# A change to a kernel

A Trainium2 kernel in Tile. Each change is traced through the code before it is run; then its result is given, and at the end why.

## The inputs

From the reference program:

~~~python
D_MODEL = 2048
BATCH = 1
SEQ = 256
DEPTH = 2
CONV_DIM = D_MODEL // 2
CONV_WIDTH = 31
NSA_HEADS = 16
NSA_HEAD_DIM = 64
NSA_KV_HEADS = 4
NSA_GROUP = NSA_HEADS // NSA_KV_HEADS
N_BRANCH = 3
CMP_LEN = 32
CMP_STRIDE = 16
CMP_HIDDEN = 2 * NSA_HEAD_DIM
SEL_LEN = 64
SEL_TOPK = 16
WINDOW = 512
Q_BLOCK = 128
FORCE_BONUS = 1e3
NEG_INF = -1e30
POOL_WINDOWS = (2, 4, 8, 16)
POOL_GROUPS = len(POOL_WINDOWS)
POOL_DIM = D_MODEL // POOL_GROUPS
D_FF = 4 * D_MODEL
EPS = 1e-6
Q_COLS = NSA_HEADS * NSA_HEAD_DIM
KV_COLS = NSA_KV_HEADS * NSA_HEAD_DIM
GATE_COLS = NSA_HEADS * N_BRANCH
IN_COLS = 2 * CONV_DIM + Q_COLS + 2 * N_BRANCH * KV_COLS + GATE_COLS
N_EVEN = (DEPTH + 1) // 2
N_ODD = DEPTH // 2
kernel_name = "hybrid_conv_nsa_pool_block"
_drawn_inputs = setup_inputs
def setup_inputs(seed: int = 0) -> dict:
    key = jax.random.key(seed)
    ks = jax.random.split(key, 24)
    nrm = lambda k, shape, s: jax.random.normal(k, shape, jnp.float32) * s
    dh = NSA_HEAD_DIM
    return {
        "x": nrm(ks[0], (BATCH, SEQ, D_MODEL), 1.0),
        "mix_norm": 1.0 + nrm(ks[1], (DEPTH, D_MODEL), 0.02),
        "mlp_norm": 1.0 + nrm(ks[2], (DEPTH, D_MODEL), 0.02),
        "w_mlp_in": nrm(ks[3], (DEPTH, D_MODEL, D_FF), D_MODEL ** -0.5),
        "w_mlp_out": nrm(ks[4], (DEPTH, D_FF, D_MODEL), D_FF ** -0.5),
        "w_in": nrm(ks[5], (N_EVEN, D_MODEL, IN_COLS), D_MODEL ** -0.5),
        "w_out": nrm(ks[6], (N_EVEN, D_MODEL, D_MODEL), D_MODEL ** -0.5),
        "conv_w": nrm(ks[7], (N_EVEN, CONV_WIDTH, CONV_DIM), CONV_WIDTH ** -0.5),
        "conv_b": nrm(ks[8], (N_EVEN, CONV_DIM), 0.01),
        "conv_ln_g": 1.0 + nrm(ks[9], (N_EVEN, CONV_DIM), 0.02),
        "conv_ln_b": nrm(ks[10], (N_EVEN, CONV_DIM), 0.01),
        "cmp_pos_k": nrm(ks[11], (N_EVEN, CMP_LEN, dh), 0.1),
        "cmp_pos_v": nrm(ks[12], (N_EVEN, CMP_LEN, dh), 0.1),
        "cmp_k_w1": nrm(ks[13], (N_EVEN, CMP_LEN * dh, CMP_HIDDEN), (CMP_LEN * dh) ** -0.5),
        "cmp_k_w2": nrm(ks[14], (N_EVEN, CMP_HIDDEN, dh), CMP_HIDDEN ** -0.5),
        "cmp_v_w1": nrm(ks[15], (N_EVEN, CMP_LEN * dh, CMP_HIDDEN), (CMP_LEN * dh) ** -0.5),
        "cmp_v_w2": nrm(ks[16], (N_EVEN, CMP_HIDDEN, dh), CMP_HIDDEN ** -0.5),
        "pool_w": nrm(ks[17], (N_ODD, POOL_GROUPS, POOL_DIM, POOL_DIM), POOL_DIM ** -0.5),
        "pool_scale": 1.0 + nrm(ks[18], (N_ODD, D_MODEL), 0.02),
        "final_norm": 1.0 + nrm(ks[19], (D_MODEL,), 0.02),
    }
def setup_inputs(seed=0):
    import zlib
    import numpy as np
    out = dict(_drawn_inputs(seed))
    spreads = {}
    factors = {'mix_norm': 3.814,
     'conv_b': 20.045,
     'conv_ln_g': 22.73,
     'conv_ln_b': 52.198,
     'cmp_pos_k': 8.0,
     'pool_scale': 17.466,
     'final_norm': 8.496,
     'mlp_norm': 7.187,
     'cmp_pos_v': 7.582}
    for name, (base, spread) in spreads.items():
        noise = np.random.default_rng([zlib.crc32(name.encode()), seed]).standard_normal(out[name].shape)
        drawn = base * np.exp(spread * noise) if base else spread * noise
        out[name] = __import__('jax').numpy.asarray(drawn.astype(out[name].dtype))
    for name, factor in factors.items():
        out[name] = (out[name] * factor).astype(out[name].dtype)
    return out
~~~

## The kernel

This version passes the check below. Parts that the changes do not touch are left out, as marked.

~~~python
from contextlib import ExitStack
import numpy as np
import concourse.bass as bass
import concourse.tile as tile
from concourse import mybir
from concourse._compat import with_exitstack
F32 = mybir.dt.float32
F32R = mybir.dt.float32r
AF = mybir.ActivationFunctionType
ALU = mybir.AluOpType
AX = mybir.AxisListType.X
PSUM = bass.MemoryType.PSUM
P = 128
S = 256
D = 2048
FF = 8192
KT = D // P
CONV = 1024
CW = 31
HEADS = 16
DH = 64
NCMP = 15
EPS = 1e-6
NEG = -1e30
AHEAD_DMA = 2
AHEAD_SPLIT = 2
RAW_BUFS = 3
PLAIN = 4
WARM = 2
RHO, SLACK, CATCH_UP = 1.0, 1.0, 1.0
W_BUFS = 3
LAST_TAP = (1, 0)
DENSE = 8
O_ORDER = ((0, 0), (1, 0), (0, 1), (1, 1), (2, 0), (2, 1), (3, 0), (3, 1))
V_MIX0, V_MIX1, V_MLP0, V_MLP1, V_CB, V_LNG, V_LNB, V_PK, V_PV, V_PS, V_GF = 0, 16, 32, 48, 64, 72, 80, 88, 104, 120, 136
POOL_W = (2, 4, 8, 16)
class Meter:
    def __init__(self, engine):
        self.engine, self.t = engine, 0.0
    def __getattr__(self, name):
        fn = getattr(self.engine, name)
        def call(*args, **kw):
            n = max(int(np.prod(x.shape[1:])) for x in args if hasattr(x, "shape"))
            self.t += 0.06 + n / 960 + (0.06 if name == "scalar_tensor_tensor" else 0)
            return fn(*args, **kw)
        return call
class Weights:
    def __init__(self, nc, vector, pool, src, n):
        self.vector = vector
        self.nc, self.pool, self.src, self.n = nc, pool, src, n
        self.raw, self.parts = {}, {}
        self.loaded = self.split = self.used = 0
        self.done, self.cut, self.lead, self.work, self.hold = 0.0, 2, 0, self.pieces(), True
    def load(self, pieces=1):
        t = self.pool.tile([P, D], F32, tag="raw", bufs=RAW_BUFS, name="wraw")
        u, n = self.loaded, D // pieces
        self.raw[u] = t
        self.loaded += 1
        for i in range(pieces):
            self.nc.sync.dma_start(t[:, i * n:(i + 1) * n], self.src[u, :, i * n:(i + 1) * n])
            yield
    def load_to(self, k):
        while self.loaded <= min(k, self.n - 1):
            for _ in self.load():
                pass
    def pieces(self):
        nc = self.nc
        while self.split < self.n:
            if self.split >= PLAIN:
                raw = self.raw.pop(self.split)
                hi = self.pool.tile([P, D], F32R, tag="whi", bufs=W_BUFS, name="whi")
                lo = self.pool.tile([P, D], F32R, tag="wlo", bufs=W_BUFS, name="wlo")
                self.parts[self.split] = (hi, lo)
                cut = self.cut
                for h in range(cut):
                    c = slice(h * (D // cut), (h + 1) * (D // cut))
                    nc.scalar.activation(hi[:, c], raw[:, c], AF.Copy)
                    self.done = (h + 0.5) / cut
# ... lines 79 to 86 left out
    def advance(self, k):
        while not self.hold and self.split < self.n and self.split + self.done < k:
            next(self.work)
    def quarter(self, q):
        self.advance(self.used + AHEAD_SPLIT - 1 + (q + 1) / 4)
    def next(self, k=4):
        u = self.used
        self.used += 1
        self.load_to(u + AHEAD_SPLIT + AHEAD_DMA)
        self.advance(u + AHEAD_SPLIT + self.lead)
        parts = (self.raw.pop(u),) if u < PLAIN else self.parts.pop(u)
        return [t.rearrange("p (k f) -> p k f", k=k) for t in parts]
@with_exitstack
def trunk(ctx: ExitStack, tc: tile.TileContext, a: dict, out: bass.AP, dump: dict | None = None):
# ... lines 101 to 103 left out
    const = ctx.enter_context(tc.tile_pool(name="const", bufs=1, side="left"))
    wpool = ctx.enter_context(tc.tile_pool(name="wpool", bufs=1, side="left"))
    act = ctx.enter_context(tc.tile_pool(name="act", bufs=1, side="left"))
    vector = Meter(nc.vector)
    pe = [0.0]
    def mm(out, w, x, **kw):
        n = int(np.prod(x.shape[1:]))
        pe[0] += max(4 * n / 2400, 0.214) if x.dtype == F32 else max(n / 2400 + 0.0025, 0.107)
        nc.tensor.matmul(out, w, x, **kw)
    W = Weights(nc, vector, wpool, a["ws"], a["ws"].shape[0])
    xraw = act.tile([P, KT, S], F32, tag="xr", bufs=1, name="xraw")
    vec = const.tile([P, a["vec"].shape[1]], F32, name="vec")
# ... lines 116 to 124 left out
    ident = const.tile([P, P], F32, name="ident")
    nc.scalar.dma_start(ident, a["ident"])
    identr = const.tile([P, P], F32R, name="identr")
    neg_half = const.tile([P, 2], F32, name="neg_half")
    vector.memset(neg_half, -0.5)
    nc.scalar.activation(const.tile([P, 2], F32, name="table"), neg_half, AF.Square)
    onesm = const.tile([P, P], F32, name="onesm")
    vector.memset(onesm, 1.0 / CONV)
    def rms(ss, scale=1.0 / D):
        ms = const.tile([P, 2], F32, tag="ms", bufs=2, name="ms")
        vector.tensor_scalar(ms, ss, scale, EPS, op0=ALU.mult, op1=ALU.add)
        r = const.tile([P, 2], F32, tag="r", bufs=2, name="r")
        nc.gpsimd.tensor_tensor(r, ms, neg_half, op=ALU.pow)
        return r
    def transpose(out, src):
        n = src.shape[0]
        pe[0] += 0.218
        nc.tensor.transpose(out, src, ident[0:n, 0:n])
    def split_evac(hi, lo, src):
        nc.scalar.activation(hi, src, AF.Copy)
        vector.tensor_sub(lo, src, hi.bitcast(F32))
    xT = [None] * 4
    x = None
    def split_x_tiles(dts, g0):
        for dt in dts:
            if dt % 4 == 0:
                xT[dt // 4] = act.tile([P, 4, 512], F32R, tag="xT", bufs=4, name="xT")
            nc.scalar.activation(xT[dt // 4][:, dt % 4, 0:256], x[:, dt], AF.Copy, scale=vec[:, g0 + dt:g0 + dt + 1])
        for dt in dts:
            t = xT[dt // 4][:, dt % 4]
            vector.scalar_tensor_tensor(t[:, 256:512], x[:, dt], vec[:, g0 + dt:g0 + dt + 1], t[:, 0:256].bitcast(F32),
                                        op0=ALU.mult, op1=ALU.subtract)
    with ExitStack() as mx:
        mix = mx.enter_context(tc.tile_pool(name="mix", bufs=1, side="right", reuse_waits="tile"))
        ps1 = mx.enter_context(ExitStack())
        ps = ps1.enter_context(tc.tile_pool(name="ps1", bufs=1, space=PSUM, reuse_waits="tile"))
        def acc1(n=256, dt=F32):
            return ps.tile([P, 512], dt, tag="acc", bufs=8, name="acc")[:, 0:n]
        zeros = mix.tile([P, 512], F32, tag="p", bufs=3, name="zeros")
        vector.memset(zeros, 0.0)
        for _ in range(WARM):
            mm(acc1(512), onesm, zeros, start=True, stop=True)
        def token_sum(src, out):
            for tok in range(2):
                mm(out[:, tok:tok + 1], src[:, tok * P:(tok + 1) * P], onesm[:, 0:1], start=(tok == 0), stop=True,
                   skip_group_check=True)
        def to_rows(src, t, out):
            for tok in range(2):
                transpose(t[:, tok * P:(tok + 1) * P], src[:, tok:tok + 1].to_broadcast([P, P]))
            nc.scalar.activation(out, t, AF.Copy)
        x32 = [mix.tile([P, 8, S], F32, tag="q8", bufs=2, name="x32") for _ in range(2)]
        sqt = mix.tile([P, 2, 4, S], F32, tag="e8", bufs=1, name="sq", padded_shape=[P, 2, 5, S])
# ... lines 177 to 188 left out
        r0 = const.tile([P, 2], F32, name="r0")
        rbc = mix.tile([P, S], F32, name="rbc")
        pss = acc1(2)
        def start_steps():
            yield lambda: (token_sum(sq[0][:, 0], pss), vector.tensor_copy(r0, rms(pss, CONV / D)))
            yield lambda: (to_rows(r0, acc1(), rbc), split_x())
        def split_x():
            lo = []
            for j in range(4):
# ... lines 198 to 200 left out
                t = act.tile([P, 4, 512], F32R, tag="xT", bufs=4, name="xT")
# ... lines 202 to 208 left out
        cw = const.tile([P, 8, CW], F32, name="cw")
        nc.scalar.dma_start(cw, a["cw"])
        conv = None
        steps = [lambda: None] * 2 + list(start_steps())
        def pump(all=False):
            nonlocal conv
            vector.t = max(vector.t, RHO * pe[0] + SLACK - CATCH_UP)
            while conv is not None and (all or vector.t < RHO * pe[0] + SLACK):
                what = next(conv, "end")
                if what == "end":
                    conv = None
                elif what == "wait":
                    return
        def beside(q):
            W.quarter(q)
            pump()
            if steps:
                steps.pop(0)()
        ln_steps = []
        def unit_cols(*accs):
            ws = [W.next(16) for _ in accs]
            for u in range(4):
                X = xT[u]
                for acc, w in zip(accs, ws):
                    for k in range(4):
                        kk_ = 4 * u + k
                        st, sp = kk_ == 0, kk_ == 15
                        if len(w) == 1:
                            mm(acc, w[0][:, kk_], x32[kk_ // 8][:, kk_ % 8], start=st, stop=sp)
                        else:
                            hi, lo = w
                            mm(acc, hi[:, kk_], X[:, k, 0:256], start=st, stop=False)
# ... lines 241 to 243 left out
        def mm3_toks(acc, X, k, hi, lo, tok, first, last):
            xh, xl = X[:, k, tok * P:(tok + 1) * P], X[:, k, 256 + tok * P:256 + (tok + 1) * P]
            mm(acc, xh, hi, start=first, stop=False)
            mm(acc, xh, lo, start=False, stop=False)
            mm(acc, xl, hi, start=False, stop=last)
        csum = mix.tile([P, S], F32, name="csum")
        def conv_ops():
            for c0 in range(0, 8, 2):
                while c0 + 1 >= conv_ready:
                    yield "wait"
                for j in range(CW):
                    for ct in (c0, c0 + 1):
                        o, w = cacc[:, ct], cw[:, ct, j:j + 1]
                        if j == 0:
                            vector.tensor_scalar(o, cin[:, ct, 0:256], w, vec[:, V_CB + ct:V_CB + ct + 1],
                                                    op0=ALU.mult, op1=ALU.add)
                        else:
                            vector.scalar_tensor_tensor(o, cin[:, ct, j:j + 256], w, o, op0=ALU.mult, op1=ALU.add)
                        yield
                if c0 == 0:
                    vector.tensor_add(csum, cacc[:, 0], cacc[:, 1])
                else:
                    for ct in (c0, c0 + 1):
                        vector.tensor_add(csum, csum, cacc[:, ct])
                        yield
        conv = conv_ops()
        def glu(g, late_g, a, late_a, out):
            sg = mix.tile([P, 256], F32, tag="row", bufs=4, name="sg")
            if late_g:
                vector.tensor_mul(sg, g, rbc)
            nc.scalar.activation(sg, sg if late_g else g, AF.Sigmoid)
            if late_a:
                vector.tensor_mul(sg, sg, rbc)
            vector.tensor_mul(out, a, sg)
# ... lines 278 to 280 left out
        for ct in range(1, 8):
# ... lines 282 to 284 left out
            if ct == 1:
                ctile = act.tile([P, 8 * 286 + 8 * 256], F32, tag="xr", bufs=1, name="ctile")
                cin = ctile[:, 0:8 * 286].rearrange("p (c t) -> p c t", c=8)
                cacc = ctile[:, 8 * 286:].rearrange("p (c t) -> p c t", c=8)
                nc.gpsimd.memset(cin[:, :, 0:30], 0.0)
                glu(g0, True, a0, True, cin[:, 0, 30:286])
            unit_cols(a_)
            glu(g, late[0], a_, late[1], cin[:, ct, 30:286])
            conv_ready = ct + 1
        w1 = []
        for i in range(2):
            t = mix.tile([P, KT, P], F32, tag="q8", bufs=2, name="w1")
            nc.gpsimd.dma_start(t, a["cmp_w1"][i])
            w1.append(t)
        w2 = const.tile([P, 2, P], F32, name="w2")
        nc.gpsimd.dma_start(w2, a["cmp_w2"])
        wgl = []
        for i in range(2):
            t = mix.tile([P, 512], F32, tag="tt", bufs=3, name="wgl")[:, 0:384]
            nc.gpsimd.dma_start(t, a["wgl"][:, i * 384:(i + 1) * 384])
            wgl.append(t.rearrange("p (k f) -> p k f", k=8))
        kk = mix.tile([P, 2, 5, 256], F32, tag="e8", bufs=1, name="kk")
        nc.gpsimd.memset(kk[:, :, 4], 0.0)
        for pr, v0 in enumerate((V_PK, V_PV)):
            nc.scalar.activation(kk[:, pr, 4, 0:32:2], vec[:, v0:v0 + 16], AF.Copy)
        for pr in range(2):
# ... lines 311 to 317 left out
        kk2 = mix.tile([P, 2, 2, 2, 256], F32R, name="kk2")
        klo = mix.tile([P, 2, 2, 256], F32R, name="klo")
        v = mix.tile([P, 2, 2, 256], F32, name="v")
        def keys_values(br):
            for i in range(2):
                acc = acc1()
                unit_cols(acc)
                hi = mix.tile([P, 256], F32R, tag="row", bufs=4, name="khi")
# ... lines 326 to 330 left out
            for u in range(2):
                hi, lo = W.next(8)
                for tok in range(2):
                    for k in range(8):
                        mm3_toks(accs[tok], xT[2 * u + k // 4], k % 4, hi[:, k], lo[:, k], tok,
                                 u == 0 and k == 0, u == 1 and k == 7)
                        if k % 4 == 3:
                            beside(2 * tok + k // 4)
            for tok in range(2):
                nc.scalar.activation(v[:, br, tok], accs[tok], AF.Copy)
        hid = mix.tile([P, 2, 4, 16], F32, name="hid")
        wg = [None]
        def hidden_steps(i):
            pc = []
            def product(k0):
                if k0 == 0:
                    pc.append(acc1(75))
                for k in range(k0, k0 + 4):
                    mm(pc[0], w1[i][:, k], kk[:, i, :, 2 * k:2 * k + 225:16], start=(k == 0), stop=(k == KT - 1))
            def silu():
                pb = const.tile([P, 1], F32, tag="pb", bufs=2, name="pb")
                vector.tensor_copy(pb, pc[0][:, 60:61])
                hz = const.tile([P, 4, 15], F32, tag="hz", bufs=2, name="hz")
                vector.tensor_scalar(hz.rearrange("p g n -> p (g n)"), pc[0][:, 0:60], pb, None, op0=ALU.add)
                hs = const.tile([P, 4, 15], F32, tag="hs", bufs=2, name="hs")
                nc.scalar.activation(hs, hz, AF.Sigmoid)
                nc.gpsimd.memset(hid[:, i, :, 15:16], 0.0)
                vector.tensor_mul(hid[:, i, :, 0:15], hz, hs)
            return [lambda k0=k0: product(k0) for k0 in range(0, KT, 4)] + [silu]
        def split_gates():
            w = mix.tile([P, KT, P], F32R, tag="q8", bufs=2, name="wg")
            wg[0] = w
            for i in range(2):
                k = slice(8 * i, 8 * i + 8)
                nc.scalar.activation(w[:, k, 48:64], wgl[i][:, :, 0:16], AF.Copy, scale=0.0)
                split_evac(w[:, k, 0:48], w[:, k, 64:112], wgl[i])
        kcT = mix.tile([P, 2, 2, 2, 16], F32R, name="kcT")
        vb = mix.tile([P, 4, 4, 64], F32, name="vb")
        def cmp_keys():
            pc = acc1(64)
            mm(pc, w2[:, 0], hid[:, 0].rearrange("p g n -> p (g n)"), start=True, stop=True)
            kc = pc.rearrange("p (m h n) -> p m h n", m=2, h=2)
            nc.scalar.activation(kcT[:, :, :, 0], kc, AF.Copy)
            nc.scalar.activation(kcT[:, :, :, 1], kc, AF.Copy, scale=0.0)
            for half in range(2):
                b = slice(64 * half, 64 * half + 64)
                vector.tensor_sub(kcT[b, :, half, 1], kc[b, :, half], kcT[b, :, half, 0].bitcast(F32))
        hv = mix.tile([P, 4, 4, 32], F32, tag="p", bufs=3, name="hv")
        nc.gpsimd.memset(hv, 0.0)
        nc.gpsimd.memset(vb, 0.0)
        def cmp_vals():
            for r in range(4):
                nc.scalar.activation(hv[:, :, r, 0:16], hid[:, 1], AF.Copy)
        def cmp_vals2():
            pc = acc1()
            for g in range(4):
                mm(pc[:, g * 64:(g + 1) * 64], hv[:, g].rearrange("p r n -> p (r n)"), w2[:, 1, 0:64],
                   start=True, stop=True)
            for r in range(4):
                nc.scalar.activation(vb[32 * r:32 * r + 32, :, r], pc[32 * r:32 * r + 32].rearrange(
                    "p (g d) -> p g d", g=4), AF.Copy)
        nop = lambda: None
        steps += [nop, nop] + hidden_steps(0) + hidden_steps(1) + [split_gates, cmp_keys,
                                                                   cmp_vals, nop, nop, cmp_vals2]
        keys_values(0)
        keys_values(1)
        assert not steps
        gates = mix.tile([P, 2, HEADS, 3], F32, name="gates")
        pg = acc1()[0:112]
        for k in range(KT):
            X, w = xT[k // 4], wg[0][:, k]
            mm(pg, w[:, 0:112], X[:, k % 4, 0:256], start=(k == 0), stop=False, skip_group_check=True)
            mm(pg[0:64], w[:, 0:64], X[:, k % 4, 256:512], start=False, stop=(k == KT - 1), skip_group_check=True)
        pump()
        gT = mix.tile([P, 256], F32, tag="row", bufs=4, name="gT")
        nc.scalar.activation(gT[0:112], pg, AF.Copy)
        pgt = [None]
        def gates_1():
            pgt = bank("T")[:, 0:224].rearrange("p (t c) -> p t c", t=2)
            for tok in range(2):
                transpose(pgt[:, tok], gT[0:112, tok * P:(tok + 1) * P])
            g = gates.rearrange("p t h b -> p t (h b)")
            nc.scalar.activation(g, pgt[:, :, 64:112], AF.Copy)
            vector.tensor_add(g, g, pgt[:, :, 0:48])
            nc.scalar.activation(g, g, AF.Sigmoid)
        masks = const.tile([P, P + 33], F32, name="masks")
        nc.gpsimd.dma_start(masks, a["masks"])
        cmaskr = const.tile([P, P], F32R, name="cmaskr")
# ... lines 419 to 423 left out
        ps = ps2.enter_context(tc.tile_pool(name="ps2", bufs=1, space=PSUM, reuse_waits="tile"))
        o_tok = mix.tile([P, 2, 1024], F32, tag="e8", bufs=1, name="o_tok")
        qT, Pt, Tt, SM, PV, PC, PP, ab = {}, {}, {}, {}, {}, {}, {}, {}
        def bank(tag, dt=F32):
            return ps.tile([P, 512], dt, tag=tag, bufs=2, name=tag)
        def of_step(s):
            return s // 4, s // 2 % 2, 1 - s % 2
        def scores(s):
            j, half, tok = of_step(s)
            n = P * (tok + 1)
            b = slice(64 * half, 64 * half + 64)
            S_ = bank("S")[:, 0:2 * n].rearrange("p (b k) -> p b k", b=2)
            q = qT[j][:, half, tok * P:(tok + 1) * P]
            mm(S_, q, kk2[:, j // 4, half, :, 0:n], start=True, stop=False)
            mm(S_, q[b], klo[b, j // 4, :, 0:n], start=False, stop=False)
            mm(S_[:, :, n - P:n], identr, cmaskr[:, None].to_broadcast([P, 2, P]), start=False, stop=True)
            if s % 4 == 0:
                SM[j] = const.tile([P, 2, 2, 2], F32, tag="sums", bufs=4, name="sums")
            nb = const.tile([P, 2], F32, tag="nb", bufs=3, name="nb")
            p = mix.tile([P, 2, n], F32, tag="p", bufs=3, name="p", padded_shape=[P, 2, 256])
            vector.tensor_reduce(nb, S_, axis=AX, op=ALU.max, negate=True)
            def exps():
                for br in range(2):
                    nc.scalar.activation(p[:, br], S_[:, br], AF.Exp, bias=nb[:, br:br + 1],
                                         accum_out=SM[j][:, tok, half, br:br + 1])
                return p
            Pt[s] = exps
        def transpose_p(s):
            n = 2 * (of_step(s)[2] + 1)
            p = Pt.pop(s).rearrange("p b (k q) -> p (b k) q", q=P)
            t = bank("T")
            for i in range(n):
                transpose(t[:, i * P:(i + 1) * P], p[:, i])
            def evac():
                tt = mix.tile([P, n, P], F32, tag="tt", bufs=3, name="tt", padded_shape=[P, 4, P])
                nc.scalar.activation(tt.rearrange("p b q -> p (b q)"), t[:, 0:n * P], AF.Copy)
                return tt
            Tt[s] = evac
        def transposed():
            for s in Tt:
                if callable(Tt[s]):
                    Tt[s] = Tt[s]()
        def values(s):
            j, half, tok = of_step(s)
            g = 2 * (j // 4) + half
            if s % 4 == 0:
                PV[j] = bank("PV").rearrange("p (t h b d) -> p t h b d", t=2, h=2, b=2)
            tt = Tt.pop(s)
            nk = tok + 1
            for br in range(2):
                for kb in range(nk):
                    mm(PV[j][:, tok, half, br], tt[:, br * nk + kb], v[:, br, kb, g * 64:(g + 1) * 64],
                       start=(s % 4 == 0 and br == 0 and kb == 0), stop=(kb == nk - 1), skip_group_check=True)
        def o_view(m, r):
            return o_tok[:, :, m * 512:(m + 1) * 512].rearrange("p t (h r d) -> p t h r d", h=2, r=4)[:, :, :, r]
        def combine(j):
            m, r = divmod(j, 4)
            w = const.tile([P, 2, 2, 2], F32, tag="w", bufs=2, name="w")
            vector.reciprocal(w, SM.pop(j))
            vector.tensor_mul(w, w, gates[:, :, 8 * m + r:8 * m + r + 5:4, 1:3])
            tmp = mix.tile([P, 2, 2, 2, 64], F32, tag="ln", bufs=3, name="cmb")
            vector.tensor_tensor(tmp.rearrange("p t h b d -> p (t h b) d"),
                                    PV.pop(j).rearrange("p t h b d -> p (t h b) d"),
                                    w.rearrange("p t h b -> p (t h b)")[:, :, None].to_broadcast([P, 8, 64]),
                                    op=ALU.mult)
            vector.tensor_add(o_view(m, r), tmp[:, :, :, 0], tmp[:, :, :, 1])
        def step(s):
            def run():
                transposed()
                if 0 <= s - 1 < 32:
                    Pt[s - 1] = Pt[s - 1]()
                if 0 <= s - 2 < 32:
                    transpose_p(s - 2)
                if s < 32:
                    scores(s)
                if 0 <= s - 4 < 32:
                    values(s - 4)
                if s >= 8 and s % 4 == 0:
                    combine((s - 8) // 4)
            return run
        def cmp_scores(j):
            m, r = divmod(j, 4)
            transposed()
            sc = (ab.pop(j)[:, 256:384] if j < 7 else bank("T")[:, 0:128]).rearrange("p (t h i n) -> p t h i n", t=2, h=2, i=2)
            for tok in range(2):
                for half in range(2):
                    mm(sc[:, tok, half], qT[j][:, half, tok * P:(tok + 1) * P], kcT[:, m, half],
                       start=(tok == 0 and half == 0), stop=True, skip_group_check=True)
            if r == 0:
                PC[m] = mix.tile([P, 2, 2, 4, 16], F32, tag="scm", bufs=1, name="scm")
            lo = const.tile([P, 2, 2, 16], F32, tag="sclo", bufs=2, name="sclo")
            nc.scalar.activation(lo, sc[:, :, :, 1], AF.Copy)
            pc = PC[m][:, :, :, r]
            vector.tensor_add(pc, sc[:, :, :, 0], lo)
            vector.tensor_add(pc, pc, madd[:, :, None].to_broadcast([P, 2, 2, 16]))
        def cmp_exp(m):
            PP[m] = mix.tile([P, 2, 2, 4, 32], F32, tag="pp", bufs=1, name="pp")
            nc.gpsimd.memset(PP[m], 0.0)
            cm = const.tile([P, 16], F32, tag="cm", bufs=2, name="cm")
            s3 = PC[m].rearrange("p t h r n -> p (t h r) n")
            vector.tensor_reduce(cm, s3, axis=AX, op=ALU.max)
            vector.tensor_tensor(s3, s3, cm[:, :, None].to_broadcast([P, 16, 16]), op=ALU.subtract)
            nc.scalar.activation(s3, s3, AF.Exp)
        def cmp_weigh(m):
            s3 = PC[m].rearrange("p t h r n -> p (t h r) n")
            sm = const.tile([P, 2, 2, 4], F32, tag="csm", bufs=2, name="csm")
            sm3 = sm.rearrange("p t h r -> p (t h r)")
            vector.tensor_reduce(sm3, s3, axis=AX, op=ALU.add)
            vector.reciprocal(sm3, sm3)
            for half in range(2):
                g = 2 * m + half
                vector.tensor_mul(sm[:, :, half], sm[:, :, half], gates[:, :, 4 * g:4 * g + 4, 0])
            vector.tensor_scalar(sm[:, 0], sm[:, 0], valid, None, op0=ALU.mult)
            pp = PP[m]
            vector.tensor_tensor(pp.rearrange("p t h r n -> p (t h r) n")[:, :, 0:16], s3,
                                    sm3[:, :, None].to_broadcast([P, 16, 16]), op=ALU.mult)
            PC[m] = pp
        def cmp_transpose(m):
            transposed()
            t = bank("T")
            for tok in range(2):
                for half in range(2):
                    i = 2 * tok + half
                    transpose(t[:, i * P:(i + 1) * P], PC[m][:, tok, half].rearrange("p r n -> p (r n)"))
            pcT = mix.tile([P, 2, 2, P], F32, tag="ln", bufs=3, name="pcT")
            nc.scalar.activation(pcT.rearrange("p t g q -> p (t g q)"), t, AF.Copy)
            PC[m] = pcT
        def cmp_values(m):
            transposed()
            for half in range(2):
                g = 2 * m + half
                pv = bank("T")
                for tok in range(2):
                    mm(pv[:, tok * 256:(tok + 1) * 256], PC[m][:, tok, half], vb[:, g].rearrange("p r d -> p (r d)"),
                       start=(tok == 0), stop=True, skip_group_check=True)
                o = o_tok[:, :, g * 256:(g + 1) * 256]
                vector.tensor_add(o, o, pv.rearrange("p (t d) -> p t d", t=2))
        yc = [None, None]
        ln = {}
        def ln_mean():
            transposed()
            pm = bank("T")[:, 0:256]
            mm(pm, onesm, csum, start=True, stop=True)
            ln["mean"] = mix.tile([P, 256], F32, tag="row", bufs=4, name="mean")
            nc.scalar.activation(ln["mean"], pm, AF.Copy)
        def pair(i):
            return cacc[:, 2 * i:2 * i + 2]
        def ln_center(i):
            vector.tensor_tensor(pair(i), pair(i), ln["mean"][:, None].to_broadcast([P, 2, 256]), op=ALU.subtract)
        def ln_square(i):
            ln[i] = mix.tile([P, 2, 256], F32, tag="ln", bufs=3, name="sq")
            nc.scalar.activation(ln[i], pair(i), AF.Square)
        def ln_add(i):
            sq = ln.pop(i)
            if i == 0:
                vector.tensor_add(csum, sq[:, 0], sq[:, 1])
            else:
                for k in range(2):
                    vector.tensor_add(csum, csum, sq[:, k])
        def ln_var():
            transposed()
            pv = bank("T")[:, 0:2]
            token_sum(csum, pv)
            ln["rstd"] = rms(pv, 1.0)
        def ln_rows():
            transposed()
            out = mix.tile([P, 256], F32, tag="row", bufs=4, name="rstd")
            to_rows(ln["rstd"], bank("T")[:, 0:256], out)
            ln["rstd"] = out
        def ln_scale(i):
            for ct in (2 * i, 2 * i + 1):
                vector.scalar_tensor_tensor(cacc[:, ct], cacc[:, ct], vec[:, V_LNG + ct:V_LNG + ct + 1],
                                               ln["rstd"], op0=ALU.mult, op1=ALU.mult)
        def bias(ct):
            return vec[:, V_LNB + ct:V_LNB + ct + 1]
        def ln_sigmoid(i):
            ln[i] = mix.tile([P, 2, 256], F32, tag="ln", bufs=3, name="lsg")
            for k in range(2):
                ct = 2 * i + k
                nc.scalar.activation(ln[i][:, k], cacc[:, ct], AF.Sigmoid, bias=bias(ct))
        def ln_swish(i):
            sg = ln.pop(i)
            for k in range(2):
                ct = 2 * i + k
                vector.scalar_tensor_tensor(cacc[:, ct], cacc[:, ct], bias(ct), sg[:, k], op0=ALU.add, op1=ALU.mult)
        def y_part(i, h):
            if i % 2 == 0 and yc[i // 2] is None:
                yc[i // 2] = mix.tile([P, 4, 512], F32R, tag="q8", bufs=2, name="yc")
            return yc[i // 2][:, 2 * (i % 2):2 * (i % 2) + 2, 256 * h:256 * h + 256]
        def ln_hi(i):
            nc.scalar.activation(y_part(i, 0), pair(i), AF.Copy)
        def ln_lo(i):
            vector.tensor_sub(y_part(i, 1), pair(i), y_part(i, 0).bitcast(F32))
        def pipelined(*stages):
            return [both(*[one(f, t - k) for k, f in enumerate(stages) if 0 <= t - k < 4])
                    for t in range(3 + len(stages))]
        both = lambda *fns: lambda: [f() for f in fns]
        one = lambda f, *a_: lambda: f(*a_)
        ln_steps = [ln_mean, nop] + pipelined(ln_center, ln_square, ln_add)
        ln_steps += [ln_var, nop, nop, ln_rows, nop] + pipelined(ln_scale, ln_sigmoid, ln_swish, ln_hi, ln_lo)
        yo = []
        def o_transposed(m, b):
            if not yo:
                yo.extend(act.tile([P, 4, 512], F32R, tag="xT", bufs=4, name="yo") for _ in range(2))
            transposed()
            tp = bank("T")
            for d2 in range(2):
                dt = 4 * m + 2 * b + d2
                for tok in range(2):
                    transpose(tp[:, d2 * 256 + tok * P:d2 * 256 + (tok + 1) * P], o_tok[:, tok, dt * P:(dt + 1) * P])
            split_evac(yo[m][:, 2 * b:2 * b + 2, 0:256], yo[m][:, 2 * b:2 * b + 2, 256:512],
                       tp.rearrange("p (d t) -> p d t", d=2))
        W.cut = 4
        steps += [gates_1]
        for j in range(8):
            if j == 7:
                steps[2] = both(steps[2], one(o_transposed, 0, 0))
                steps[3] = both(steps[3], one(o_transposed, 0, 1))
            qT[j] = mix.tile([P, 2, 256], F32R, tag="q", bufs=2, name="q")
            ab[j] = bank("acc")
            acc = ab[j][:, 0:256]
            unit_cols(acc)
            for h in range(2):
                b = slice(64 * h, 64 * h + 64)
                nc.scalar.activation(qT[j][b, h], acc[b], AF.Copy, scale=DH ** -0.5)
            for h in range(2):
                b, o = slice(64 * h, 64 * h + 64), slice(64 - 64 * h, 128 - 64 * h)
                vector.scalar_tensor_tensor(qT[j][o, h], acc[b], DH ** -0.5, qT[j][b, h].bitcast(F32),
                                               op0=ALU.mult, op1=ALU.subtract)
            new = [step(4 * j + i) for i in range(4)]
            new[1] = both(new[1], one(cmp_scores, j))
            if j == 7:
                new += [step(s) for s in range(32, 37)]
            m = j // 4
            if j % 4 == 3:
                new[2] = both(new[2], one(cmp_exp, m))
                new[3] = both(new[3], one(cmp_weigh, m))
            if j == 4:
                new[2] = both(new[2], one(cmp_transpose, 0))
            if j == 5:
                new[1] = both(new[1], one(cmp_values, 0))
            if j == 7:
                new[6] = both(new[6], one(cmp_transpose, 1))
                new[8] = both(new[8], one(cmp_values, 1))
            if j == 0:
                new.insert(0, nop)
            steps += new
        xt = [None] * 4
        def load_x(i, n, tag, bufs):
            t = (act if tag == "xT" else mix).tile([P, n, S], F32, tag=tag, bufs=bufs, name="xt",
                                                   padded_shape=[P, 8, S])
            nc.sync.dma_start(t, a["xT"][:, 4 * i:4 * i + n])
            for q in range(n // 4):
                xt[i + q] = t[:, 4 * q:4 * q + 4]
        load_x(0, 8, "xT", 4)
        load_x(2, 4, "xT", 4)
        def o_half():
            if ln_steps and conv is None:
                ln_steps.pop(0)()
            for _ in range(2 if len(steps) > DENSE else 1):
                if steps:
                    steps.pop(0)()
            pump()
        def out_unit(acc, Y, u, between, done):
            hi, lo = W.next()
            order = [(k, i) for k in range(4) for i in range(2)] if u == 0 else [(k, i) for i in range(2) for k in range(4)]
            for n, (k, i) in enumerate(order):
                X = Y[:, k]
                for ft in range(2):
                    o, f = acc[i][:, ft], slice((2 * i + ft) * P, (2 * i + ft + 1) * P)
                    mm(o, hi[:, k, f], X[:, 0:256], start=(u == 0 and k == 0 and ft == 0), stop=False,
                       skip_group_check=True)
                    mm(o, hi[:, k, f], X[:, 256:512], start=False, stop=False, skip_group_check=True)
                    mm(o, lo[:, k, f], X[:, 0:256], start=False, stop=(u == 1 and k == 3), skip_group_check=True)
                if u == 1 and k == 3:
                    done(i)
                if n % 2:
                    W.quarter(n // 2)
                    between()
        accs = {}
        for dc, u in O_ORDER:
            if (dc, u) == (1, 0):
                while len(steps) > 4:
                    steps.pop(0)()
            if u == 0:
                accs[dc] = [bank("S" if dc % 2 else "acc").rearrange("p (f t) -> p f t", f=2) for _ in range(2)]
            if u == 1 and dc == 0:
                while steps:
                    steps.pop(0)()
                o_transposed(1, 0)
                o_transposed(1, 1)
                load_x(3, 4, "e8", 1)
            def add(i):
                d = xt[dc][:, 2 * i:2 * i + 2]
                vector.tensor_add(d, d, accs[dc][i])
            out_unit(accs[dc], yo[u], u, o_half, add)
            if (dc, u) == LAST_TAP:
                pump(all=True)
        while len(ln_steps) > 2:
            ln_steps.pop(0)()
        if "cacc" in dump:
            nc.sync.dma_start(dump["cacc"], cacc)
        if "o_tok" in dump:
            nc.sync.dma_start(dump["o_tok"], o_tok)
        ps2.close()
        ps = ctx.enter_context(tc.tile_pool(name="ps3", bufs=1, space=PSUM, reuse_waits="tile"))
        def bank3():
            return ps.tile([P, 512], F32, tag="acc", bufs=8, name="acc")
        x = act.tile([P, KT, S], F32, tag="xr", bufs=1, name="x")
        for dc, u in O_ORDER:
            if u == 0:
                accs[dc] = [bank3().rearrange("p (f t) -> p f t", f=2) for _ in range(2)]
            def finish(i):
                dt = 4 * dc + 2 * i
                vector.tensor_add(x[:, dt:dt + 2], xt[dc][:, 2 * i:2 * i + 2], accs[dc][i])
                split_x_tiles((dt, dt + 1), V_MLP0)
            out_unit(accs[dc], yc[u], u, lambda: ln_steps and ln_steps.pop(0)(), finish)
        if "x1" in dump:
            nc.sync.dma_start(dump["x1"], x)
    W.lead, W.cut = 1, 2
    mlp = ctx.enter_context(tc.tile_pool(name="mlp", bufs=1, side="right", reuse_waits="tile"))
    def add_squares(dt, ssq, add=True):
        if dt == 0:
            nc.scalar.activation(ssq, x[:, dt], AF.Square)
        else:
            j = mlp.tile([P, 256], F32, tag="sq", bufs=2, name="sq")
            nc.scalar.activation(j, x[:, dt], AF.Square)
            if add:
                vector.tensor_add(ssq, ssq, j)
            return j
    def ssq_tile():
        return mlp.tile([P, 256], F32, tag="ssq", bufs=2, name="ssq")
    def unit_wide(acc, X):
        hi, lo = W.next(16)
        for k in range(16):
            Xk = X[k // 4][:, k % 4]
            if k < 15:
                mm(acc, hi[:, k], Xk, start=(k == 0), stop=False)
            mm(acc[:, 0:256], lo[:, k], Xk[:, 0:256], start=False, stop=False)
        mm(acc, hi[:, 15], Xk, start=False, stop=True)
    def both_halves(acc):
        b = mlp.tile([P, 256], F32, tag="b", bufs=3, name="b")
        nc.scalar.activation(b, acc[:, 256:512], AF.Copy)
        t = mlp.tile([P, 256], F32, tag="t", bufs=3, name="t")
        vector.tensor_add(t, acc[:, 0:256], b)
        return t
    def hidden(acc, h):
        t = both_halves(acc)
        vector.scalar_tensor_tensor(t, t, 0.0, t, op0=ALU.max, op1=ALU.mult)
        split_evac(h[:, 0:256], h[:, 256:512], t)
    def h_tile():
        return mlp.tile([P, 4, 512], F32R, tag="h", bufs=5, name="h")
    def first_hidden(out):
        accs = [bank3() for _ in range(4)]
        for u in range(4):
            hi, lo = W.next()
            for ft in range(4):
                f = slice(ft * P, (ft + 1) * P)
                for k in range(4):
                    X = xT[u][:, k]
                    last = u == 3 and k == 3
                    if not last:
                        mm(accs[ft], hi[:, k, f], X, start=(u == 0 and k == 0), stop=False)
                    mm(accs[ft][:, 0:256], lo[:, k, f], X[:, 0:256], start=False, stop=False)
                    if last:
                        mm(accs[ft], hi[:, k, f], X, start=False, stop=True)
                if last:
                    hidden(accs[ft], out[:, ft])
            yield
    def run_mlp(after, first=None):
        ssq = ssq_tile()
        r2 = mlp.tile([P, 256], F32, tag="r2", bufs=2, name="r2")
        for c in range(4):
            hT = []
            for ft in range(16):
                if ft % 4 == 0:
                    hT.append(h_tile())
                if c == 0 and ft < 4:
                    if ft == 0:
                        for _ in first_hidden(hT[0]) if first is None else first(hT):
                            pass
                    continue
                acc = bank3()
                unit_wide(acc, xT)
                hidden(acc, hT[-1][:, ft % 4])
                if c == 0 and 4 <= ft < 12:
                    add_squares(2 * ft - 8, ssq)
                    add_squares(2 * ft - 7, ssq)
                if c == 0 and ft == 14:
                    pr = bank3()[:, 0:256]
                    mm(pr, onesm, ssq, start=True, stop=True)
                    vector.tensor_scalar(r2, pr, CONV / D, EPS, op0=ALU.mult, op1=ALU.add)
                    vector.reciprocal(r2, r2)
            for dt in range(16):
                acc = bank3()
                if c == 3 and dt == 15:
                    hi, lo = W.next(16)
                    acc = acc[:, 0:256]
                    for k in range(16):
                        X = hT[k // 4][:, k % 4]
# ... lines 824 to 826 left out
                    t = mlp.tile([P, 256], F32, tag="t", bufs=3, name="t")
                    vector.tensor_mul(t, acc, r2)
                else:
                    unit_wide(acc, hT)
                    t = both_halves(acc)
# ... lines 832 to 835 left out
    def factor(parts):
        pss = bank3()[:, 0:2]
        for i, ssq in enumerate(parts):
            for tok in range(2):
                mm(pss[:, tok:tok + 1], ssq[:, tok * P:(tok + 1) * P], onesm[:, 0:1], start=(i == 0 and tok == 0),
                   stop=True, skip_group_check=True)
        return rms(pss, CONV / D)
    pm = mlp.tile([P, 2, 4, 256], F32R, name="pm")
    def load_pm(i):
        pmf = mlp.tile([P, 4, 256], F32, tag="z", bufs=4, name="pmf")
        nc.scalar.dma_start(pmf.rearrange("p g t -> p (g t)"), a["pm"][:, i * 1024:(i + 1) * 1024])
        return lambda: nc.scalar.activation(pm[:, i], pmf, AF.Copy)
    pm_parts = [load_pm(i) for i in range(2)]
    first_cols = mlp.tile([P, 4, 15], F32, name="first_cols")
    nc.scalar.dma_start(first_cols.rearrange("p g t -> p (g t)"), a["first_cols"].to_broadcast([P, 60]))
    psw = mlp.tile([P, KT], F32, name="psw")
# ... lines 852 to 855 left out
    def after0(dt):
        split_x_tiles((dt,), V_MIX1)
        add_squares(dt, ssq1)
        if pm_parts:
            pm_parts.pop()()
# ... lines 861 to 863 left out
    def pool_project(gi):
        hi, lo = W.next()
        acc = [bank3() for _ in range(2)]
        X = xT[gi]
        for k in range(4):
            for tok in range(2):
                xh, xl = (X[:, k, i * 256 + tok * P:i * 256 + (tok + 1) * P] for i in range(2))
                mm(acc[tok], xh, hi[:, k], start=(k == 0), stop=False)
                mm(acc[tok], xh, lo[:, k], start=False, stop=False)
                mm(acc[tok], xl, hi[:, k], start=False, stop=(k == 3))
        return acc
    def pool_split(acc):
        z = [mlp.tile([P, 2, 512], F32R, tag="z", bufs=4, name="z") for _ in range(2)]
        for tok in range(2):
            nc.scalar.activation(z[tok][:, 0], acc[tok], AF.Copy, scale=r1[:, tok:tok + 1])
        for tok in range(2):
            vector.scalar_tensor_tensor(z[tok][:, 1], acc[tok], r1[:, tok:tok + 1], z[tok][:, 0].bitcast(F32),
                                        op0=ALU.mult, op1=ALU.subtract)
        return z
    def pool_mean(gi, z):
        acc = [bank3().rearrange("p (f t) -> p f t", f=2) for _ in range(2)]
        for ft in range(4):
            o, f = acc[ft // 2][:, ft % 2], slice(ft * P, (ft + 1) * P)
            for i in range(2):
                mm(o, z[0][:, i, f], pm[:, 0, gi], start=(ft % 2 == 0 and i == 0), stop=False, skip_group_check=True)
                mm(o[:, P:256], z[1][:, i, f], pm[:, 1, gi, P:256], start=False, stop=(i == 1), skip_group_check=True)
        for i in range(2):
            o = acc[i][:, :, 0:15]
# ... lines 892 to 897 left out
    def pool_and_first(hT):
        pool_mean(1, z1)
        units = first_hidden(hT[0])
        z2 = pool_split(proj2)
        next(units)
        pool_mean(2, z2)
        z3 = pool_split(proj3)
        next(units)
        pool_mean(3, z3)
        yield from units
# ... lines 908 to 916 left out
    def last(dt):
        sq = add_squares(dt, ssq2, dt < 15)
        if dt == 15:
            sums.append(factor([ssq2, sq]))
        nc.scalar.activation(x[:, dt], x[:, dt], AF.Copy, scale=vec[:, V_GF + dt:V_GF + dt + 1])
    run_mlp(last, pool_and_first)
    row = bank3()[:, 0:256]
    for tok in range(2):
        transpose(row[:, tok * P:(tok + 1) * P], sums[0][:, tok:tok + 1].to_broadcast([P, P]))
    rs = mlp.tile([P, 256], F32, tag="t", bufs=3, name="rs")
# ... lines 927 to 933 left out
def _units(w, k, f):
    K, F = w.shape
    u = w.reshape(K // (k * P), k, P, F // f, f).transpose(3, 0, 2, 1, 4)
    return u.reshape(-1, P, k * f)
def _layout(i):
# ... lines 939 to 947 left out
    parts += [_units(q, 16, P)]
    for half in (w_out[1024:], w_out[:1024]):
        u = _units(half, 4, 512).reshape(4, 2, P, D)
        parts.append(np.stack([u[o] for o in O_ORDER]))
    def mlp(l):
        for c in range(4):
            fs = slice(c * 2048, (c + 1) * 2048)
            w1 = n["w_mlp_in"][l][:, fs]
            if c == 0:
                yield _units(w1[:, :512], 4, 512)
                w1 = w1[:, 512:]
            yield _units(w1, 16, P)
            yield _units(n["w_mlp_out"][l][fs], 16, P)
# ... lines 961 to 974 left out
    cnt = np.minimum(t[None] + 1, np.array(POOL_W)[:, None])
    for g, w in enumerate(POOL_W):
        back = t[None, :] - t[:, None]
        pm[:, g] = ((back >= 0) & (back < w)) - (back == 0) * cnt[g][None]
# ... lines 979 to 990 left out
def kernel(**inputs):
    import concourse.bacc as bacc
    from concourse.bass_utils import run_bass_kernel_spmd
    arrays = _layout(inputs)
    nc = bacc.Bacc("TRN2", target_bir_lowering=False, num_devices=1)
    aps = {k: nc.dram_tensor(f"in_{k}", v.shape, mybir.dt.from_np(v.dtype), kind="ExternalInput").ap()
           for k, v in arrays.items()}
    out = nc.dram_tensor("out", (P, KT, S), F32, kind="ExternalOutput").ap()
    with tile.TileContext(nc) as tc:
        trunk(tc, aps, out)
    r = run_bass_kernel_spmd(nc, [{f"in_{k}": v for k, v in arrays.items()}], core_ids=[0])
    return r.results[0]["out"].transpose(2, 1, 0).reshape(1, S, D)
~~~

## The check

Each version is built for the chip and then run in the instruction-level simulator with its race detector on. The run must end, and the outputs must be finite and agree with the reference within bounds. A version can fail by a data race, a semaphore race, a deadlock, NaN or inf, wrong values, a read of memory that it has not written, or a refusal by the build. The simulator fills memory that was never written with NaN and refuses most reads of bytes that still belong to an earlier tile. Tile gives a tile its slot at its first write; tiles of one tag take their slots in the order in which the code first writes them, while other ready work may be reordered; a deadlock over slots is found when the kernel is built.

## Change 1, to the kernel above

~~~diff
--- before.py
+++ after.py
@@ -516,13 +516,15 @@
             pc = PC[m][:, :, :, r]
             vector.tensor_add(pc, sc[:, :, :, 0], lo)
             vector.tensor_add(pc, pc, madd[:, :, None].to_broadcast([P, 2, 2, 16]))
-        def cmp_exp(m):
+        def cmp_max(m):
             PP[m] = mix.tile([P, 2, 2, 4, 32], F32, tag="pp", bufs=1, name="pp")
             nc.gpsimd.memset(PP[m], 0.0)
             cm = const.tile([P, 16], F32, tag="cm", bufs=2, name="cm")
             s3 = PC[m].rearrange("p t h r n -> p (t h r) n")
             vector.tensor_reduce(cm, s3, axis=AX, op=ALU.max)
             vector.tensor_tensor(s3, s3, cm[:, :, None].to_broadcast([P, 16, 16]), op=ALU.subtract)
+        def cmp_exp(m):
+            s3 = PC[m].rearrange("p t h r n -> p (t h r n)")
             nc.scalar.activation(s3, s3, AF.Exp)
         def cmp_weigh(m):
             s3 = PC[m].rearrange("p t h r n -> p (t h r) n")
@@ -548,16 +550,15 @@
             pcT = mix.tile([P, 2, 2, P], F32, tag="ln", bufs=3, name="pcT")
             nc.scalar.activation(pcT.rearrange("p t g q -> p (t g q)"), t, AF.Copy)
             PC[m] = pcT
-        def cmp_values(m):
+        def cmp_values(m, half):
             transposed()
-            for half in range(2):
-                g = 2 * m + half
-                pv = bank("T")
-                for tok in range(2):
-                    mm(pv[:, tok * 256:(tok + 1) * 256], PC[m][:, tok, half], vb[:, g].rearrange("p r d -> p (r d)"),
-                       start=(tok == 0), stop=True, skip_group_check=True)
-                o = o_tok[:, :, g * 256:(g + 1) * 256]
-                vector.tensor_add(o, o, pv.rearrange("p (t d) -> p t d", t=2))
+            g = 2 * m + half
+            pv = bank("T")
+            for tok in range(2):
+                mm(pv[:, tok * 256:(tok + 1) * 256], PC[m][:, tok, half], vb[:, g].rearrange("p r d -> p (r d)"),
+                   start=(tok == 0), stop=True, skip_group_check=True)
+            o = o_tok[:, :, g * 256:(g + 1) * 256]
+            vector.tensor_add(o, o, pv.rearrange("p (t d) -> p t d", t=2))
         yc = [None, None]
         ln = {}
         def ln_mean():
@@ -656,15 +657,19 @@
                 new += [step(s) for s in range(32, 37)]
             m = j // 4
             if j % 4 == 3:
-                new[2] = both(new[2], one(cmp_exp, m))
-                new[3] = both(new[3], one(cmp_weigh, m))
+                new[2] = both(new[2], one(cmp_max, m))
+                new[3] = both(new[3], one(cmp_exp, m))
             if j == 4:
+                new[0] = both(new[0], one(cmp_weigh, 0))
                 new[2] = both(new[2], one(cmp_transpose, 0))
             if j == 5:
-                new[1] = both(new[1], one(cmp_values, 0))
+                new[1] = both(new[1], one(cmp_values, 0, 0))
+                new[2] = both(new[2], one(cmp_values, 0, 1))
             if j == 7:
+                new[4] = both(new[4], one(cmp_weigh, 1))
                 new[6] = both(new[6], one(cmp_transpose, 1))
-                new[8] = both(new[8], one(cmp_values, 1))
+                new[7] = both(new[7], one(cmp_values, 1, 0))
+                new[8] = both(new[8], one(cmp_values, 1, 1))
             if j == 0:
                 new.insert(0, nop)
             steps += new
@@ -686,8 +691,7 @@
             pump()
         def out_unit(acc, Y, u, between, done):
             hi, lo = W.next()
-            order = [(k, i) for k in range(4) for i in range(2)] if u == 0 else [(k, i) for i in range(2) for k in range(4)]
-            for n, (k, i) in enumerate(order):
+            for n, (i, k) in enumerate((i, k) for i in range(2) for k in range(4)):
                 X = Y[:, k]
                 for ft in range(2):
                     o, f = acc[i][:, ft], slice((2 * i + ft) * P, (2 * i + ft + 1) * P)
~~~

### Trace

1. The diff, hunk by hunk.
 - `cmp_exp` is divided. `cmp_max(m)` keeps the `pp` tile and its memset, `cm` (const, bufs=2), the reduce and the subtract. The new `cmp_exp(m)` does only the `AF.Exp`, in place on `PC[m]`, through the view `"p t h r n -> p (t h r n)"`.
 - `cmp_values(m)` becomes `cmp_values(m, half)`: one bank of tag `T`, two matmuls and one add into `o_tok[:, :, g*256:(g+1)*256]`.
 - The schedule changes. On j=3 and j=7 `cmp_max` is on `new[2]` and `cmp_exp` on `new[3]`. `cmp_weigh(0)` moves to j=4 `new[0]`, `cmp_weigh(1)` to j=7 `new[4]`. `cmp_values(0, 0/1)` go to j=5 `new[1]`/`new[2]`, and `cmp_values(1, 0/1)` to j=7 `new[7]`/`new[8]`.
 - `out_unit` walks i outermost, k innermost, for u=0 also.

2. Is the new view in `cmp_exp` legal? `PC[m]` is the whole tile `[P, 2, 2, 4, 16]`, contiguous in the free dimension, so the merge yields `[P, 256]`. ScalarE reads and writes SBUF fp32 in place. At `new[3]`, `PC[m]` is still the `scm` tile, since `PC[m] = pp` happens only in `cmp_weigh`, one step later. The subtract that writes it was issued in `new[2]`, and the tile dependence orders the two engines. This closes.

3. Does the later `cmp_weigh(0)` collide with the single `scm` slot? `PC[1]` is created in `cmp_scores(4)` under `if r == 0:`, carried by j=4 `new[1]`. `cmp_weigh(0)` is on j=4 `new[0]`, one step earlier, and its last read of `PC[0]`'s scores is the multiply into `pp`. So the old tile's readers precede the new tile's first write. The `pp` slot: `PP[0]` is last read by `cmp_transpose(0)` at j=4 `new[2]`; `PP[1]` is memset at j=7 `new[2]`. Both close. `gates` is written in `gates_1`, the first step of all.

4. Chain for m=1: j=7 gives `new = [step(28), ..., step(31)]` plus `[step(s) for s in range(32, 37)]`. Thus `new[4]` is step(32), `new[6]` step(34), `new[7]` step(35), `new[8]` step(36). Max is at 30, exp at 31, weigh at 32, transpose at 34, values half 0 at 35, half 1 at 36. `PC[1]` is scores until 32, `pp` until 34, then `pcT`. The names are right at every read.

5. Is `pcT` (tag `ln`, bufs=3) held too long? For m=0 it is born with step(18) and last read with step(22); between them only `combine(3)` in step(20) takes an `ln` tile, released at once. For m=1 it lives from step(34) to step(36), the same steps as before. This closes.

6. Bank `T`, bufs=2: `cmp_values` calls `transposed()` first, so the evacuation belonging to a transpose of the same step is issued before `pv` is claimed. The add frees `pv` without needing a later step. This closes.

7. The add is `vector.tensor_add(o, o, pv...)`, so it needs `o` written already. Who writes `o_tok`? Only `combine(j)`: `vector.tensor_add(o_view(m, r), tmp[...0], tmp[...1])`, which overwrites and does not accumulate. With `o_view` split as `(h r d)` over 512 columns, `combine(j)` writes heads 8m+r and 8m+4+r. It runs in `step(s)` under `if s >= 8 and s % 4 == 0: combine((s - 8) // 4)`.
 - j=0..3 (heads 0..7): s = 8, 12, 16, 20.
 - j=4: s=24, heads 8 and 12. j=5: s=28, heads 9 and 13. j=6: s=32, heads 10 and 14. j=7: s=36, heads 11 and 15.

8. First case, m=0: `cmp_values(0, 0)` is on j=5 `new[1]` = step(21) and half 1 on step(22). `combine(3)` is in step(20). All heads 0..7 are written first. `o_transposed(0, ...)` is joined to `steps[2]` and `steps[3]` at j=7; if each unit pops four steps (part of `unit_cols` is left out) these are steps 25 and 26, past step(22). This half closes.

9. Second case, m=1: does `cmp_values(1, 0)` follow `combine(7)`? It is on `new[7]`, and `both` runs step(35) first. 35 % 4 = 3, so step(35) has no combine. The slice is g=2, columns 512..767, heads 8 to 11. Head 11 is columns 704..767 (512 + 3*64). Its sole writer before this is `combine(7)`, in step(36) = `new[8]`, one step later. `steps` is a list popped from the front, so the order is fixed in the code on every run, and Tile tracks dependences in that order.

10. What does the add read in those columns? `o_tok` is tag `e8`, bufs=1, whose slot earlier held `sq` and `kk` (2*5*256 fp32, larger than `o_tok`'s 2048). Columns 704..767 of `o_tok`, for both tokens, have not been written under that name, so the bytes are the earlier tile's. That is the read the simulator refuses. Beyond it, `combine(7)` would then overwrite head 11 and drop its compressed branch, giving wrong values. Before the change `cmp_values(1)` sat wholly on `new[8]`, after step(36). `cmp_values(1, 1)` on `new[8]` runs after `combine(7)` and is sound.

11. `out_unit` order: each `acc[i]` is its own bank. `start=(u == 0 and k == 0 and ft == 0)` still comes on the first matmul issued to that bank, and the ft=1 columns then find clear bits and overwrite, as the Trainium skill's PSUM page says for disjoint columns. `done(i)` fires only for u=1, whose order is unchanged. For `yc`, at most two `ln_steps` can remain; they would touch only `yc[1]` and be popped during unit (0,0), before (0,1) reads it. This closes.

12. Weighing: one fault is certain on every schedule, the read of head 11's unwritten columns of `o_tok` by `cmp_values(1, 0)` in step(35). The lost contribution is its later effect and would show as wrong values only if the read were let through. The forecast is a failure by a read of memory not written by its tile.

Verdict before the run: it reads memory that it has not written, or goes out of bounds (chance of passing: 3 in 100).

### Result

The version read memory that it had not written, or went out of bounds.

~~~text
RuntimeError: Attempt to read data for sbuf tensor o_tok_2024 (id: 148) accessed memory that's potentially conflicting with
  - sq_108 (line 176, id: 19)
  - kk_1065 (line 306, id: 89)
~~~

## Trying a fix

Steps 9 and 10 of the trace hold: `o_tok_2024` is the tile read, and `sq_108` (line 176) and `kk_1065` (line 306) are the earlier tiles of tag `e8`. Both halves for m=1 need `combine(7)` first, so `new[8]` is the earliest sound place.

~~~diff
--- before.py
+++ after.py
@@ -669,5 +669,5 @@
                 new[4] = both(new[4], one(cmp_weigh, 1))
                 new[6] = both(new[6], one(cmp_transpose, 1))
-                new[7] = both(new[7], one(cmp_values, 1, 0))
+                new[8] = both(new[8], one(cmp_values, 1, 0))
                 new[8] = both(new[8], one(cmp_values, 1, 1))
             if j == 0:
~~~

The nested `both` on `new[8]` runs step(36) with `combine(7)`, then half 0, then half 1, so heads 8 to 15 are written before either add. The two `pv` tiles use both `T` banks in one step, as the passing kernel did, and `pcT` lives no longer than there. The earlier m=0 split, the max/exp/weigh split and the new `out_unit` order stay; their orders check out, leaving a small risk. Chance of passing: 93 in 100.

The patched version passed the check.

The pass confirms the moved line: both halves now follow step(36), with the divided softmax steps and the new `out_unit` order present, though no run tested those hunks alone; the patched version was not run on a chip. The patch cures the fault. It gives up spreading the m=1 values over two steps; a further entry after `new[8]` for half 1 would likely keep that, untried.

## Why change 1 failed

The deciding rule is the stated check: most reads of bytes that still belong to an earlier tile are refused, this add's read of `o` among them. The order of the code, which Tile's dependences follow, supplies the rest. Before the change, `cmp_values(1)` sat wholly on `new[8]`, where `both` runs step(36) and its combine first.

A chip would be harmed too (not run): `combine` overwrites, so head 11 would lose its compressed branch.

The trace in hindsight. The forecast was right. Step 9 decided it, by placing `cmp_values(1, 0)` before `combine(7)`, and step 10 added the slot history, which the message bears out.

Step 8 rested on a left-out part of `unit_cols`, for "if each unit pops four steps", and said so. The lost head 11 contribution is the same misplacement; the patched version has neither effect. It keeps the divided `cmp_exp` and the new `out_unit` order, so its pass supports steps 2 and 11 in the simulator only.

To carry over. When an in-place add into a shared tile is moved earlier in a schedule list, list which step first writes each column it reads, and check that the last such writer still comes before it.
